# A change to a kernel

A Trainium2 kernel in Tile. Each change is traced through the code before it is run; then its result is given, and at the end why.

## The inputs

From the reference program:

~~~python
D_MODEL = 1024
BATCH = 1
SEQ = 256
DEPTH = 2
MEM_LEN = 256
BLOCK_Q = 128
H_A = 8
DH_A = 64
DC_A = 128
H_IDX = 8
DH_IDX = 64
TOPK_MAX = 256
H_SB = 8
DH_SB = 64
C_CONV = 512
CONV_W = 3
W_A = H_A * DH_A
W_SB = H_SB * DH_SB
W_BRANCH = 512
N_BRANCH = 3
H_X = 4
DH_X = 128
D_FF = 2816
N_BUCKETS = 32
MAX_DISTANCE = 128
DN_ALPHA = (2 * DEPTH) ** 0.25
DN_BETA = (8 * DEPTH) ** -0.25
LN_EPS = 1e-5
N_LN = 4
SPLITS = (W_A, DC_A, H_IDX * DH_IDX, DH_IDX, H_IDX, W_SB, W_SB, W_SB,
          C_CONV, C_CONV, C_CONV, D_MODEL, D_MODEL, D_MODEL)
P_TOTAL = sum(SPLITS)
GRID_W = 64
CTX_LEN = 256
N_EVEN = (DEPTH + 1) // 2
N_ODD = DEPTH // 2
MIX_WIDTH = D_MODEL
DA_HEADS = 4
DA_DK = 64
DA_DV = 2 * DA_DK
MLA_HEADS = 4
MLA_NOPE = 128
MLA_ROPE = 64
MLA_V = 128
MLA_Q_LORA = 256
MLA_KV_LORA = 128
EV_IN = 3 * DA_HEADS * 2 * DA_DK + MLA_Q_LORA + MLA_KV_LORA + MLA_ROPE
NA_HEADS = 16
NA_DH = 64
NA_KH = 8
NA_KW = 16
D_FF_2 = -(-8 * D_MODEL // (3 * 256)) * 256
Q_BLOCK = 128
def setup_inputs(seed=0):
    out = dict(first_inputs(seed))
    for name, value in second_inputs(seed + 1).items():
        if name != "x":
            out[name + "_2"] = value
    return out
def setup_inputs(seed=0):
    import zlib
    import numpy as np
    out = dict(_drawn_inputs(seed))
    spreads = {}
    factors = {'b_gate': 8.0,
     'kv_norm_g': 8.0,
     'rel_bias': 8.0,
     'norm_mix_g_2': 3.995,
     'da_q_g_2': 6.94,
     'da_k_g_2': 8.0,
     'da_lq1_2': 64.0,
     'da_lk1_2': 64.0,
     'da_lq2_2': 8.0,
     'da_lk2_2': 8.0,
     'da_out_g_2': 3.253,
     'mla_q_a_g_2': 8.0,
     'mla_kv_a_g_2': 8.0,
     'mla_q_g_2': 8.0,
     'mla_k_g_2': 8.0,
     'mla_kr_g_2': 8.0,
     'na_q_g_2': 8.0,
     'na_k_g_2': 8.0,
     'na_rpb_2': 6.785}
    for name, (base, spread) in spreads.items():
        noise = np.random.default_rng([zlib.crc32(name.encode()), seed]).standard_normal(out[name].shape)
        drawn = base * np.exp(spread * noise) if base else spread * noise
        out[name] = __import__('jax').numpy.asarray(drawn.astype(out[name].dtype))
    for name, factor in factors.items():
        out[name] = (out[name] * factor).astype(out[name].dtype)
    return out
~~~

## The kernel

This version passes the check below. Parts that the changes do not touch are left out, as marked.

~~~python
import math
from contextlib import ExitStack, nullcontext
import numpy as np
import concourse.bass as bass
import concourse.tile as tile
from concourse import mybir
from concourse._compat import with_exitstack
F32 = mybir.dt.float32
F32R = mybir.dt.float32r
I32 = mybir.dt.int32
AF = mybir.ActivationFunctionType
ALU = mybir.AluOpType
AX = mybir.AxisListType
PSUM = bass.MemoryType.PSUM
DRAM = bass.MemoryType.DRAM
P = 128
D = 1024
KT = D // P
T = 256
NT = T // P
DFF = 2816
FT = DFF // P
DEPTH = 2
ALPHA = float((2 * DEPTH) ** 0.25)
LN_EPS = 1e-5
EPS = 1e-6
NEG = -1e30
NONCAUSAL = -3.0e38
TAKEN = -3.4e38
IDX_SCALE = float(8 ** -0.5 * 64 ** -0.5)
UNIT = 2048
RSQRT_SCALE = 2.0 ** (-13 / 27)
RSQRT_SEED = 1597463007.0 + round(-13 / 27 * 2 ** 23) - 2.0 ** 31
class Split:
    def __init__(self, net, n):
        self.hs = [net.four(F32R) for _ in range(n // 4)]
        self.ls = [net.four(F32R) for _ in range(n // 4)]
    def h(self, k, c=slice(None)):
        return self.hs[k // 4][:, k % 4, c]
    def l(self, k, c=slice(None)):
        return self.ls[k // 4][:, k % 4, c]
    def put(self, net, i, c, y):
        net.split(self.hs[i][:, :, c], self.ls[i][:, :, c], y)
class Joint:
    def __init__(self, net):
        tile = lambda: net.k4(F32R).rearrange("p (s k t) -> p s k t", s=2, k=2)
        self.hs = [tile() for _ in range(KT // 2)]
        self.ls = [tile() for _ in range(KT // 2)]
    def h(self, k):
        return self.hs[k // 2][:, :, k % 2]
    def l(self, k):
        return self.ls[k // 2][:, :, k % 2]
class Stream:
    def __init__(self, joint, s):
        self.joint = joint
        self.s = s
    def h(self, k, c=slice(None)):
        return self.joint.hs[k // 2][:, self.s, k % 2, c]
    def l(self, k, c=slice(None)):
        return self.joint.ls[k // 2][:, self.s, k % 2, c]
    def put(self, net, i, c, y):
        for j in range(2):
            net.split(self.joint.hs[2 * i + j][:, self.s, :, c], self.joint.ls[2 * i + j][:, self.s, :, c],
                      y[:, 2 * j:2 * j + 2])
class Weights:
    def __init__(self, half, parts):
        self.half = half
        self.parts = parts
    def at(self, o, n):
        i, o = divmod(o, self.half)
        wh, wl = self.parts[i]
        return wh[:, o:o + n], wl[:, o:o + n]
class Net:
    def __init__(self, ctx, tc, I, out):
        self.tc = tc
        self.nc = tc.nc
        self.I = I
        self.out = out
        self.cp = ctx.enter_context(tc.tile_pool(name="cp", bufs=1))
        self.wp = ctx.enter_context(tc.tile_pool(name="wp", bufs=1))
        self.sp = ctx.enter_context(tc.tile_pool(name="sp", bufs=1))
        self.pp = ctx.enter_context(tc.tile_pool(name="pp", bufs=4, space=PSUM))
        self.dp = ctx.enter_context(tc.tile_pool(name="dp", bufs=1, space=DRAM))
        self.n = 0
        self.holds = [None]
        self.early = 0
        self.kinds = 0
        self.ended = []
    def t(self, shape, tag, bufs, dt=F32, pool=None):
        self.n += 1
        return (pool or self.sp).tile(shape, dt, tag=tag, name=f"{tag}_{self.n}", bufs=bufs)
    def const(self, shape, name, dt=F32):
        return self.cp.tile(shape, dt, tag=name, name=name, bufs=1)
    def k4(self, dt=F32):
        return self.t([P, 1024], "k4", 20, dt)
    def k2(self, dt=F32):
        return self.t([P, 512], "k2", 7, dt)
    def k1(self, dt=F32):
        return self.t([P, 256], "k1", 6, dt)
    def a2(self, dt=F32):
        return self.t([P, 512], "a2", 8, dt)
    def a1(self, dt=F32):
        return self.t([P, 256], "a1", 4, dt)
    def four(self, dt=F32):
        return self.k4(dt).rearrange("p (k t) -> p k t", k=4)
    def ps(self, tag="pa"):
        self.n += 1
        return self.pp.tile([P, 512], F32, tag=tag, name=f"{tag}_{self.n}", bufs=4)
    def pj(self):
        return self.ps("pj")
    def load(self, dst, src):
        self.nc.sync.dma_start(dst, src)
    def weight(self, src, n, amid=None):
        half = n // 2 if n > UNIT // 2 else n
        parts = []
        for o in range(0, n, half):
            wf = self.t([P, UNIT // 2], "wf", 3, pool=self.wp)[:, :half]
            if not amid:
                self.load(wf, src[:, o:o + half])
            wh = self.t([P, UNIT // 2], "wh", 6, F32R, pool=self.wp)[:, :half]
            wl = self.t([P, UNIT // 2], "wl", 5, F32R, pool=self.wp)[:, :half]
            if len(self.holds) > 1 and self.early == 0:
                self.holds.pop(0)
                self.early = 2
            self.early -= 1
            if amid:
                for i, c in enumerate((slice(0, half // 2), slice(half // 2, half))):
                    self.load(wf[:, c], src[:, o:o + half][:, c])
                    self.split(wh[:, c], wl[:, c], wf[:, c])
                    next(amid, None)
            else:
                with self.after(self.holds[0]):
                    self.split(wh, wl, wf)
            parts.append((wh, wl))
        return Weights(half, parts)
    def skew(self, units, *stages, step=None, ordered=False):
        vals = [None] * len(units)
        for t in range(len(units) + len(stages) - 1):
            for n, stage in enumerate(stages):
                if 0 <= t - n < len(units):
                    with self.after(self.mark if ordered else None):
                        vals[t - n] = stage(*units[t - n], vals[t - n])
                if n == 1 and step:
                    step(t)
    def split(self, h, l, x):
        self.nc.scalar.copy(h, x)
        self.nc.vector.tensor_tensor(l, x, h.bitcast(F32), ALU.subtract)
    def mm3(self, ps, sh, sl, mh, ml, start, stop):
        mm = self.nc.tensor.matmul
        mm(ps, sh, mh, start=start, stop=False)
        mm(ps, sh, ml, start=False, stop=False)
        self.mark = mm(ps, sl, mh, start=False, stop=stop).ins
    def colsA(self, ps, w, base, step, xs):
        m = ps.shape[0]
        for k in range(KT):
            wh, wl = w.at(base + k * step, m)
            self.mm3(ps, wh, wl, xs.h(k), xs.l(k), k == 0, k == KT - 1)
    def pair(self, src, xs):
        w = self.weight(src, UNIT)
        ps = self.pj()
        for c in range(2):
            self.colsA(ps[:, c * T:(c + 1) * T], w, c * KT * P, P, xs)
        return ps
    def groupB(self, src, width, streams, major=False, between=None):
        todo = [(s, tb) for s in range(len(streams)) for tb in range(NT)]
        w = [self.weight(src[0], 4 * width, between)]
        w.append(self.weight(src[1], 4 * width))
        banks = {}
        for u, (s, tb) in ([(u, x) for x in todo for u in range(2)] if major else
                           [(u, x) for u in range(2) for x in todo]):
            c = slice(tb * P, (tb + 1) * P)
            if u == 0:
                banks[s, tb] = self.pj()
            ps = banks[s, tb]
            for k in range(4):
                j = 4 * u + k
                wh, wl = w[u].at(k * width, width)
                self.mm3(ps[:, :width], streams[s].h(j, c), streams[s].l(j, c), wh, wl, j == 0, j == KT - 1)
            if u == 1:
                yield s, tb, ps
    def rsqrt(self, v, n):
        V = self.nc.vector
# ... lines 183 to 203 left out
    def warm(self, func, src):
        self.nc.scalar.activation(self.t([P, 1], "warm", 2), src[:, 0:1], func, scale=0.0)
    def transposes(self, blocks, tag="pa"):
        ps = self.ps(tag)
        for i, b in enumerate(blocks):
            self.nc.tensor.transpose(ps[:, i * P:(i + 1) * P], b, self.ident)
        return ps
    def layer_norm(self, x, tb, acc, scale, gb, eps, xs, after):
        nc = self.nc
        V = nc.vector
        r = x[tb]
        y = x[tb] = self.k4()
        halves = [slice(i * 512, (i + 1) * 512) for i in range(2)]
        rsum = self.t([P, 2], "rsum", 2)
        ss4 = self.t([P, 4], "ss", 2)
        ss, near = ss4[:, :3], ss4[:, 3:]
        for i, s in enumerate(halves):
            with self.after(after):
                V.scalar_tensor_tensor(r[:, s], r[:, s], scale, acc[i], ALU.mult, ALU.add, accum_out=rsum[:, i:i + 1])
            if i == 0:
                V.tensor_scalar(near, rsum[:, 0:1], -2.0 / D, None, ALU.mult)
            nc.scalar.activation(self.k2(), r[:, s], AF.Square, bias=near, accum_out=ss[:, i:i + 1])
        jk = self.t([P, 2], "jc", 2)
        both = self.t([P, 2], "nm", 2)
        nm, far = both[:, 0:1], both[:, 1:2]
        V.tensor_scalar(jk, rsum, -1.0 / D, 0.0, ALU.mult, ALU.add, accum_out=nm)
        V.tensor_tensor(far, nm, near, ALU.subtract)
        V.scalar_tensor_tensor(ss[:, 2:3], far, -float(D), far, ALU.mult, ALU.mult)
        V.scalar_tensor_tensor(y[:, halves[0]], r[:, halves[0]], nm, gb[0][:, halves[0]], ALU.add, ALU.mult)
        jk = self.t([P, 3], "jd", 2)
        ve = self.t([P, 1], "ve", 2)
        V.tensor_scalar(jk, ss, 1.0 / D, eps, ALU.mult, ALU.add, accum_out=ve)
        rs = self.rsqrt(ve, 1)
        c = slice(tb * P, (tb + 1) * P)
        for i, s in enumerate(halves):
            if i == 1:
                V.scalar_tensor_tensor(y[:, s], r[:, s], nm, gb[0][:, s], ALU.add, ALU.mult)
            z = V.scalar_tensor_tensor(y[:, s], y[:, s], rs, gb[1][:, s], ALU.mult, ALU.add)
            if xs is not None:
                ps = self.transposes([y[:, (4 * i + k) * P:(4 * i + k + 1) * P] for k in range(4)])
                xs.put(self, i, c, ps.rearrange("p (k t) -> p k t", k=4))
        return z.ins
    def after(self, ins):
        return nullcontext() if ins is None else self.tc.issue_after(ins)
    def held(self, holds):
        self.holds = [None, *holds]
        self.early = 2
    def load_split(self, src):
        xs = Split(self, KT)
        for i in range(2):
            f = self.four()
            self.load(f, src[:, 4 * i:4 * i + 4])
            self.split(xs.hs[i], xs.ls[i], f)
        return xs
    def ln_params(self, l, i):
        gb = [self.k4() for _ in range(2)]
        for j, nm in enumerate(("ln_g", "ln_b")):
            self.load(gb[j], self.I[nm][l, i:i + 1, :].broadcast_to((P, D)))
        return gb
    def post_ln(self, acc, x, scale, l, i, eps, want_xs=True):
        gb = self.ln_params(l, i)
        xs = Split(self, KT) if want_xs else None
        z, zs = None, []
        for tb in range(NT):
            z = self.layer_norm(x, tb, acc[tb], scale, gb, eps, xs, z)
            zs.append(z)
        self.held(zs)
        return xs
    def ffn_in(self, src, streams, between=None):
        nc = self.nc
        n = len(streams)
        gs = []
        def at(i, u):
            return gs[u][:, :, i] if n == 2 else gs[u // 2][:, 2 * u % 4:2 * u % 4 + 2]
        def more():
            gs.append(self.k4().rearrange("p (j s t) -> p j s t", j=2, s=2) if n == 2 else self.four())
        more()
        for s, tb, ps in self.groupB(src, 512, streams, True, between):
            a = self.k1()
            nc.scalar.activation(a, ps[:, :256], AF.Silu)
            nc.vector.tensor_tensor(a, a, ps[:, 256:], ALU.mult)
            pt = self.transposes([a[:, j * P:(j + 1) * P] for j in range(2)])
            nc.scalar.copy(at(s, 0)[:, :, tb * P:(tb + 1) * P], pt[:, :256].rearrange("p (j t) -> p j t", j=2))
        for j in range(2, FT):
            w = self.weight(src[j], UNIT)
            if not between or j > 9:
                self.mods(n)
            if j % (4 // n) == 0:
                more()
            if n == 2:
                ps, pb = self.pj(), self.ps()
                for c, p in enumerate((ps, pb)):
                    self.colsA(p, w, c * KT * P, P, streams[0].joint)
                a = self.k2()
                nc.scalar.activation(a, ps, AF.Silu)
                nc.vector.tensor_tensor(gs[j // 2][:, j % 2], a.rearrange("p (s t) -> p s t", s=2),
                                        pb.rearrange("p (s t) -> p s t", s=2), ALU.mult)
            else:
                ps = self.pj()
                for c in range(2):
                    self.colsA(ps[:, c * T:(c + 1) * T], w, c * KT * P, P, streams[0])
                a = self.k1()
                nc.scalar.activation(a, ps[:, :T], AF.Silu)
                nc.vector.tensor_tensor(gs[j // 4][:, j % 4], a, ps[:, T:], ALU.mult)
        return at
    def ffn_out(self, src, n, g, amid=iter(()), done=()):
        def part(i, u):
            gh = self.k2(F32R).rearrange("p (k t) -> p k t", k=2)
            gl = self.a2(F32R).rearrange("p (k t) -> p k t", k=2)
            self.split(gh, gl, g(i, u))
            return gh, gl
        return self.projB(src, n, FT, part, amid, done)
    def projB(self, src, n, nk, part, amid=iter(()), done=()):
        accs = [[[self.ps(tag) for _ in range(2)] for _ in range(NT)] for tag in ("pa", "pj")[:n]]
        nu = nk // 2
        tail = [[] for _ in range(n)]
        for u in range(nu):
            w = self.weight(src[u], UNIT)
            now = [part(i, u) for i in range(n)]
            next(amid, None)
            if nk == FT:
                self.mods(n)
            for i in range(n):
                unit = (*now[i], w)
                if u < nu - 2:
                    self.outB(accs[i], [unit], u == 0, False)
                else:
                    tail[i].append(unit)
        for _ in amid:
            pass
# ... lines 334 to 338 left out
    def outB(self, acc, units, first, last):
        n = 2 * len(units)
        for tb in range(NT):
            c = slice(tb * P, (tb + 1) * P)
            for k, nh in ([(k, nh) for nh in range(2) for k in range(n)] if last else
                          [(k, nh) for k in range(n) for nh in range(2)]):
                yh, yl, w = units[k // 2]
                wh, wl = w.at(k % 2 * D + nh * 512, 512)
                self.mm3(acc[tb][nh], yh[:, k % 2, c], yl[:, k % 2, c], wh, wl, first and k == 0, last and k == n - 1)
    def projS(self, src, ys, nk, amid=iter(())):
        def part(i, u):
            o = 2 * u % 4
            return ys[i].hs[u // 2][:, o:o + 2], ys[i].ls[u // 2][:, o:o + 2]
        return self.projB(src, len(ys), nk, part, amid)
    def softmax(self, ps, groups, scale, p):
        nc = self.nc
        V = nc.vector
# ... lines 356 to 367 left out
    def scale_groups(self, p, groups, sm):
        for i, (a, b) in enumerate(groups):
            self.nc.vector.tensor_scalar(p[:, a:b], p[:, a:b], sm[:, i:i + 1], None, ALU.mult)
    def constants(self):
        nc = self.nc
        I = self.I
# ... lines 374 to 379 left out
        ps = self.ps()
        nc.tensor.matmul(ps[:8, :384], rb, oh, start=True, stop=True)
        wv = self.k2()[:8, :384]
        nc.scalar.copy(wv, ps[:8, :384])
        dr = self.dp.tile([8, 384], F32, name="t5", tag="t5")
        self.load(dr, wv)
        self.t5dram = dr
    def mixer(self, l, xs):
        nc = self.nc
        V = nc.vector
        A = nc.scalar
        I = self.I
        mm = nc.tensor.matmul
        wA = I["mix_A"][l]
        G = [(0, P), (P, 3 * P)]
        vs = self.k4().rearrange("p (t d) -> p t d", t=NT)
        for _, tb, ps in self.groupB(I["mix_vs"][l], 512, [xs], True):
            A.copy(vs[:, tb], ps)
        ps = self.pair(wA[0], xs)
        ckr = self.k1()
        A.copy(ckr, ps[:, :T])
        ikT = self.k1()
        A.copy(ikT, ps[:, T:])
        self.warm(AF.Exp, ikT)
        wiw = self.weight(I["mix_iw"][l], 64)
        ps = self.pj()
# ... lines 406 to 408 left out
        ps = self.ps()
# ... lines 410 to 417 left out
        ps = self.transposes([ckr[:, tb * P:(tb + 1) * P] for tb in range(NT)])
# ... lines 419 to 429 left out
        ps = self.transposes([ckn[:, tb] for tb in range(NT)])
# ... lines 431 to 499 left out
        def gate():
            ps = self.pair(wA[15 + len(gates) // 2], xs)
            for c in range(2):
                n = len(gates)
                if n % 4 == 0:
                    gate.g4 = self.four()
                A.activation(gate.g4[:, n % 4], ps[:, c * T:(c + 1) * T], AF.Sigmoid, bias=bg[:, n % 3, n // 3:n // 3 + 1])
                gates.append(gate.g4[:, n % 4])
        def probabilities(bm):
            p = self.a2()
            sm = self.softmax(bm, G, 1.0, p)
            self.scale_groups(p, G, sm)
            return p
        def queries(kind, hp, _):
            if kind:
                return None
            ql = self.a2().rearrange("p (c t) -> p c t", c=2)
            banks = [self.ps() for _ in range(2)]
            for j in range(2):
                b = slice(64 * j, 64 * j + 64)
                mm(banks[j][:, :T], wuk[b, hp], qaT[b, hp], start=True, stop=True)
            for j in range(2):
                A.mul(ql[:, j], banks[j][:, :T], 0.125)
            return ql
# ... lines 524 to 554 left out
        def turned(kind, hp, ps):
            return [self.causalT(p) for p in ps]
# ... lines 557 to 570 left out
        def heads(kind, hp, ol):
            if kind:
                return
            ps = self.ps()
            for i in range(2):
                mm(ps[64 * i:64 * i + 64, :T], wuv[:, 2 * hp + i], ol[:, i], start=True, stop=True)
            self.split(ys[0].h(hp), ys[0].l(hp), ps[:, :T])
        between = {0: (conv, 0), 1: (conv, 1), 2: (conv, 2), 3: (conv, 3)}
        def aside(t):
            if t in between:
                between[t][0](*between[t][1:])
            elif t > 4:
                gate()
        self.skew([(kind, hp) for kind in range(2) for hp in range(4)], queries, weights, turned, values, heads, step=aside)
        merged = Split(self, KT)
        for j in range(KT):
# ... lines 587 to 591 left out
            for i in range(3):
                dst = ps[:, i * T:(i + 1) * T] if i < 2 else p2[:, :T]
                for k in range(4):
                    wh, wl = w.at((i * 4 + k) * P, P)
                    self.mm3(dst, wh, wl, ys[i].h(k), ys[i].l(k), k == 0, k == 3)
            m = [self.k1() for _ in range(3)]
            for i in range(3):
                V.tensor_tensor(m[i], gates[3 * j + i], ps[:, i * T:(i + 1) * T] if i < 2 else p2[:, :T], ALU.mult)
            V.tensor_tensor(m[0], m[0], m[1], ALU.add)
            V.tensor_tensor(m[0], m[0], m[2], ALU.add)
            self.split(merged.h(j), merged.l(j), m[0])
        self.warm(AF.Exp, gates[-1])
        return self.projS(I["w_mix_outB"][l], [merged], KT)[0]
    def causalT(self, p):
        ps = self.transposes([p[:, i * P:(i + 1) * P] for i in range(3)])
        pT = self.a2()
        self.nc.scalar.copy(pT[:, :384], ps[:, :384])
        return pT
    def causal_scores(self, q, k):
        mm = self.nc.tensor.matmul
        banks = [self.ps() for _ in range(2)]
        for qs, ks, cs in ((slice(0, P), slice(0, P), slice(0, P)), (slice(P, T), slice(0, T), slice(P, 384))):
            for i in range(2):
                b = slice(64 * i, 64 * i + 64)
                mm(banks[i][:, cs], q[b, qs], k[b, ks], start=True, stop=True)
        return banks
    def causal_pv(self, pss, vs, pTs):
        mm = self.nc.tensor.matmul
        for ps, v, pT in zip(pss, vs, pTs):
            mm(ps, v[0], pT[:, 0:T], start=True, stop=False)
        for ps, v, pT in zip(pss, vs, pTs):
            mm(ps[:, P:T], v[1], pT[:, T:384], start=False, stop=True)
    def mem_kv(self, l):
        A = self.nc.scalar
        I = self.I
        mem = self.load_split(I["memT"])
        kT = self.four()
        v = self.k4().rearrange("p (t d) -> p t d", t=NT)
        self.kv[l] = kT, v
        for u in range(2):
            ps = self.pair(I["xa_k"][l, u], mem)
            A.copy(kT[:, 2 * u:2 * u + 2], ps.rearrange("p (c t) -> p c t", c=2))
        for _, tb, ps in self.groupB(I["xa_v"][l], 512, [mem]):
            A.copy(v[:, tb], ps)
    def cross(self, l, xs):
        A = self.nc.scalar
        I = self.I
        mm = self.nc.tensor.matmul
        kT, v = self.kv[l]
        G = [(0, T), (T, 2 * T)]
        y = Split(self, 4)
        ps = []
        for _, tb, pq in self.groupB(I["xa_q"][l], 512, [xs], True):
# ... lines 645 to 649 left out
            for hp in range(2):
                bank = self.pj()
                for i in range(2):
                    h = 2 * hp + i
                    mm(bank[:, i * T:(i + 1) * T], qT[:, h * P:(h + 1) * P], kT[:, h], start=True, stop=True)
                p = self.a2()
                sm = self.softmax(bank, G, float(P ** -0.5), p)
                self.scale_groups(p, G, sm)
                ps.append(p)
        self.warm(AF.Silu, ps[3])
        w = [self.weight(I["xa_woB"][l][u], UNIT) for u in range(2)]
        accs = []
        for tb in range(NT):
            c = slice(tb * P, (tb + 1) * P)
            tag = "pj" if tb else "pa"
            po = self.ps(tag)
            for hp in range(2):
                p = ps[2 * tb + hp]
                pt = self.transposes([p[:, n * P:(n + 1) * P] for n in range(4)], tag)
                pT = self.a2()
                A.copy(pT, pt)
                for i in range(2):
                    h = 2 * hp + i
                    for kb in range(2):
                        mm(po[:, h * P:(h + 1) * P], v[:, kb, h * P:(h + 1) * P],
                           pT[:, (2 * i + kb) * P:(2 * i + kb + 1) * P], start=kb == 0, stop=kb == 1)
            y.put(self, 0, c, po.rearrange("p (h t) -> p h t", h=4))
            acc = [self.ps() for _ in range(2)]
            for nh in range(2):
                for k in range(4):
                    wh, wl = w[k // 2].at(k % 2 * D + nh * 512, 512)
                    self.mm3(acc[nh], y.h(k, c), y.l(k, c), wh, wl, k == 0, k == 3)
            accs.append(acc)
        return accs
    def first_block(self, dbg=None, depth=DEPTH):
        I = self.I
        xs = Split(self, KT)
        f = [self.four() for _ in range(2)]
        def load_x():
            for k, n in ((0, 2), (2, 2), (4, 4)):
                i, c = k // 4, slice(k % 4, k % 4 + n)
                self.load(f[i][:, c], I["xT"][:, k:k + n])
                self.split(xs.hs[i][:, c], xs.ls[i][:, c], f[i][:, c])
                yield
            self.load(self.ident, I["c_ident"])
        self.ident = self.const([P, P], "ident")
        between = load_x()
        next(between)
        self.zero = self.const([P, 1], "zero")
        self.nc.vector.memset(self.zero, 0.0)
        self.kv = {}
        for l in range(depth):
            g = self.ffn_in(I["ffn_w_inA"][l, 0], [xs], between if l == 0 else None)
            if l == 0:
                self.constants()
                x = [self.k4() for _ in range(NT)]
                for tb in range(NT):
                    self.load(x[tb], I["xN"][:, tb])
            (acc,) = self.ffn_out(I["ffn_w_outB"][l, 0], 1, g)
            xs = self.post_ln(acc, x, 2 * ALPHA, l, 0, 4 * LN_EPS)
            if dbg: dbg(f"x{l}0", x)
            acc = self.mixer(l, xs)
            self.mem_kv(l)
            xs = self.post_ln(acc, x, ALPHA, l, 1, LN_EPS)
            if dbg: dbg(f"x{l}1", x)
            acc = self.cross(l, xs)
            xs = self.post_ln(acc, x, ALPHA, l, 2, LN_EPS)
            if dbg: dbg(f"x{l}2", x)
            g = self.ffn_in(I["ffn_w_inA"][l, 1], [xs])
            (acc,) = self.ffn_out(I["ffn_w_outB"][l, 1], 1, g, self.second_params() if l == DEPTH - 1 else iter(()))
            xs = self.post_ln(acc, x, 2 * ALPHA, l, 3, 4 * LN_EPS, want_xs=l < DEPTH - 1)
            if dbg: dbg(f"x{l}3", x)
        return x
    def conditions(self):
        self.cond = self.const([P, 2, D], "cond")
        self.load(self.cond, self.I["cond"].rearrange("(o s) d -> o s d", o=1).broadcast_to((P, 2, D)))
        self.nc.scalar.activation(self.cond, self.cond, AF.Silu)
    def adaln(self):
        nc = self.nc
        V = nc.vector
        I = self.I
# ... lines 731 to 733 left out
        def fetch():
            if todo:
                l, n = todo.pop(0)
                w = self.t([P, D], "wa", 1, pool=self.wp)
                self.load(w, I["mod_wT"][l, n])
                ws.append((l, n, w))
        fetch()
        yield
        while ws:
            l, n, w = ws.pop(0)
            kind, k = divmod(n, KT)
            if n == 0:
# ... lines 746 to 749 left out
                self.load(ng, I["norm_gT"][l])
            streams = 2 if l == 0 or kind < 2 else 1
            for s in range(streams):
                junk = self.t([P, D], "k2", 7, mybir.dt.bfloat16)
                V.scalar_tensor_tensor(junk, w, 1.0, self.cond[:, s], ALU.mult, ALU.mult, accum_out=mod[:, n, s:s + 1])
                if s == streams - 1:
                    fetch()
                if k < KT - 1 or s < streams - 1:
                    yield
            if k == KT - 1:
                part = mod[:, kind * KT:(kind + 1) * KT, :streams]
                wide = lambda a: a.rearrange("p (k o) -> p k o", o=1).broadcast_to((P, KT, streams))
                V.tensor_tensor(part, part, wide(bias[:, kind * KT:(kind + 1) * KT]), ALU.add)
                if kind in (1, 4):
                    V.scalar_tensor_tensor(part, part, 1.0, wide(ng[:, kind // 3]), ALU.add, ALU.mult)
                self.kinds += 1
                if kind in (2, 5):
                    self.ended.append((l, kind))
                yield
    def mods(self, n):
        for _ in range(n):
            next(self.products, None)
    def until(self, thirds):
        while self.kinds < 2 * thirds:
            self.mods(1)
        while self.ended:
            l, kind = self.ended.pop(0)
            n = 2 if l == 0 else 1
            rows = n * KT
            pt = self.pj()
            self.nc.tensor.transpose(pt[:rows, :P], self.mod[l][:, kind * KT:(kind + 1) * KT, :n].rearrange("p k s -> p (k s)"), self.ident)
            row = self.k1()[:rows, :P]
            self.nc.scalar.copy(row, pt[:rows, :P])
            self.gates[l, kind] = self.dp.tile([rows, P], F32, name=f"gate{l}{kind}", tag=f"gate{l}{kind}")
            self.load(self.gates[l, kind], row)
    def modulated(self, x, mod, kind, s, xs=None):
        gen = self.modulating(x, mod, kind, s, xs)
        while True:
            try:
                next(gen)
            except StopIteration as end:
                return end.value
    def modulating(self, x, mod, kind, s, xs=None, aside=False):
        nc = self.nc
        V = nc.vector
        xs = xs or Split(self, KT)
        zs = []
        for tb in range(NT):
            ss = self.t([P, 1], "ve", 2)
            xn = self.k4()
            nc.scalar.activation(xn, x[tb], AF.Square, accum_out=ss)
            V.tensor_scalar(ss, ss, 1.0 / D, EPS, ALU.mult, ALU.add)
            rs = self.rsqrt(ss, 1)
            c = slice(tb * P, (tb + 1) * P)
            for i in range(2):
                e = slice(i * 512, (i + 1) * 512)
                z = V.tensor_scalar(xn[:, e], x[tb][:, e], rs, None, ALU.mult)
            yield
            for i in range(2):
                ps = self.transposes([xn[:, (4 * i + k) * P:(4 * i + k + 1) * P] for k in range(4)], "pj" if aside else "pa")
                y = self.k2().rearrange("p (k t) -> p k t", k=4)
                for k in range(4):
                    j = 4 * i + k
                    shift = mod[:, 3 * kind * KT + j, s:s + 1]
                    scale = mod[:, (3 * kind + 1) * KT + j, s:s + 1]
                    if k % 2:
                        V.tensor_scalar(y[:, k], ps[:, k * P:(k + 1) * P], scale, shift, ALU.mult, ALU.add)
                    else:
                        nc.scalar.activation(y[:, k], ps[:, k * P:(k + 1) * P], AF.Identity, bias=shift, scale=scale)
                xs.put(self, i, c, y)
            zs.append(z.ins)
            yield
        if not aside:
            self.held(zs)
        return xs
    def gated(self, x, acc, l, kind, s, out=None):
        V = self.nc.vector
        gate = self.k4()
        rows = self.gates[l, kind].rearrange("(o k s) c -> o s k c", o=1, k=KT)[:, s]
        self.load(gate.rearrange("p (k c) -> p k c", k=KT), rows.broadcast_to((P, KT, P)))
        for tb in range(NT):
            for nh in range(2):
                c = slice(nh * 512, (nh + 1) * 512)
                t = self.k2()
                V.tensor_tensor(t, acc[tb][nh], gate[:, c], ALU.mult)
# ... lines 835 to 837 left out
    def rms_scales(self, src, n, w, sq):
        V = self.nc.vector
        self.nc.scalar.activation(sq[:, :n * w], src, AF.Square)
        ss = self.t([P, 8], "ss8", 4)[:, :n]
        V.reduce_sum(ss, sq[:, :n * w].rearrange("p (h d) -> p h d", h=n), axis=AX.X)
        V.tensor_scalar(ss, ss, 1.0 / w, EPS, ALU.mult, ALU.add)
        return self.rsqrt(ss, n)
    def mul_heads(self, dst, src, rs, n, w):
        r3 = rs.rearrange("p (h o) -> p h o", o=1).broadcast_to((P, n, w))
        self.nc.vector.tensor_tensor(dst, src, r3, ALU.mult)
    def rope(self, dst, src, tab, n):
        V = self.nc.vector
# ... lines 850 to 860 left out
    def even_params(self):
        nc = self.nc
        V = nc.vector
        I = self.I
# ... lines 865 to 872 left out
        self.load(e["gT"], I["even_gT"])
        la = self.k1().rearrange("p (n d) -> p n d", n=4)
        for n, nm in enumerate(("da_lq1", "da_lk1", "da_lq2", "da_lk2")):
            self.load(la[:, n], I[nm].broadcast_to((P, 64)))
        lp = self.k1()[:, :128].rearrange("p (n d) -> p n d", n=2)
        V.tensor_tensor(lp[:, 0], la[:, 0], la[:, 1], ALU.mult)
        V.tensor_tensor(lp[:, 1], la[:, 2], la[:, 3], ALU.mult)
        ls = self.t([P, 2], "ls", 1)
        V.reduce_sum(ls, lp, axis=AX.X)
        nc.scalar.activation(ls, ls, AF.Exp)
        nl = self.t([P, 1], "nl", 1)
        V.tensor_tensor(nl, ls[:, 1:2], ls[:, 0:1], ALU.subtract)
        lam_init = 0.8 - 0.6 * math.exp(0.0)
        V.tensor_scalar(nl, nl, -lam_init, None, ALU.add)
# ... lines 887 to 905 left out
    def latent_block(self, o, ps, tb, isx, e):
        nc = self.nc
        V = nc.vector
        A = nc.scalar
        mm = nc.tensor.matmul
# ... lines 911 to 983 left out
    def even_project(self, streams, e):
        A = self.nc.scalar
        I = self.I
# ... lines 987 to 997 left out
        for s, tb, ps in self.groupB(I["ev_da"][2], 512, streams, True):
# ... lines 999 to 1024 left out
    def latent_attend(self, q, kv, y):
        A = self.nc.scalar
        mm = self.nc.tensor.matmul
# ... lines 1028 to 1030 left out
        def weights(h, tb):
            c = slice(tb * P, (tb + 1) * P)
            ps = self.pj()
            for j, k in enumerate(kv):
                mm(ps[:, j * T:(j + 1) * T], q["qnT"][:, h, c], k["knT"][:, h], start=True, stop=False)
                mm(ps[:, j * T:(j + 1) * T], q["qrT"][:, h // 2, c], k["krT"][:, h % 2], start=False, stop=True)
            p = self.k4()
            sm = self.softmax(ps, [(0, nk)], float(192 ** -0.5), p)
            self.scale_groups(p, [(0, nk)], sm)
            return p
        def values(h, tb, p):
            c = slice(tb * P, (tb + 1) * P)
            if tb == 0:
                po[h] = self.ps()
            pT = p[:, 512:]
            for i in range(nb):
                mm(po[h][:, c], kv[i // 2]["mv"][:, i % 2, h], pT[:, i * P:(i + 1) * P], start=i == 0, stop=i == nb - 1)
            if tb == NT - 1:
                A.copy(y[:, h], po[h][:, :T])
        return [((h, tb), nb, weights, values, None) for h in range(4) for tb in range(NT)]
    def diff_attend(self, q, kv, e, y):
        V = self.nc.vector
        A = self.nc.scalar
        mm = self.nc.tensor.matmul
# ... lines 1055 to 1073 left out
        def values(tb, h, a):
            if h == 0:
                po[tb] = self.ps()
            aT = a[:, 512:]
            for i in range(nb):
                mm(po[tb][:, h * P:(h + 1) * P], aT[:, i * P:(i + 1) * P], kv[i // 2]["dv"][:, i % 2, h * P:(h + 1) * P],
                   start=i == 0, stop=i == nb - 1)
        def norm(tb, h):
            if h == 3:
                c = slice(tb * P, (tb + 1) * P)
                on = self.k2().rearrange("p (h d) -> p h d", h=4)
                rs = self.rms_scales(po[tb], 4, P, self.k2())
                self.mul_heads(on, po[tb].rearrange("p (h d) -> p h d", h=4), rs, 4, P)
                pt = self.transposes([on[:, h] for h in range(4)])
                V.tensor_scalar(y[:, :, c], pt.rearrange("p (h t) -> p h t", h=4), e["gT"][:, 8:9], e["og"],
                                ALU.mult, ALU.mult)
        return [((tb, h), nb, weights, values, norm) for tb in range(NT) for h in range(4)]
    def attend(self, units):
        def turned(u, nb, w, v, n, p):
            pt = self.transposes([p[:, i * P:(i + 1) * P] for i in range(nb)])
            self.nc.scalar.copy(p[:, 512:512 + nb * P], pt[:, :nb * P])
            return p
        self.skew(units, lambda u, nb, w, v, n, _: w(*u), lambda u, nb, w, v, n, p: p, turned,
                  lambda u, nb, w, v, n, p: v(*u, p), lambda *_: None, lambda u, nb, w, v, n, _: n and n(*u))
    def odd_project(self, streams, g, half, o):
        A = self.nc.scalar
        I = self.I
# ... lines 1101 to 1116 left out
                    def turn(q=q, n=n, dst=o[s][nm, half][:, :, tb * P:(tb + 1) * P]):
                        pt = self.transposes([q[:, h * P:(h + 1) * P] for h in range(4)])
                        A.activation(dst, pt.rearrange("p (h t) -> p h t", h=4), AF.Copy, scale=g[:, n:n + 1])
                yield
    def odd_attention(self, streams, g):
        nc = self.nc
        V = nc.vector
        A = nc.scalar
        mm = nc.tensor.matmul
# ... lines 1126 to 1131 left out
        for _ in self.odd_project(streams, g, 0, kv):
# ... lines 1133 to 1135 left out
        def biases(hp):
            for h in (2 * hp, 2 * hp + 1):
                raw = self.k2()[:, :384]
                for rr in range(2):
                    src = bass.AP(tensor=rpb.tensor, offset=rpb.offset + h * 465 + (5 - rr) * 31 - 48,
                                  ap=[[1, 64], [31, 6], [1, 64]])
                    self.load(raw[rr * 64:rr * 64 + 64].rearrange("p (e k) -> p e k", e=6), src)
                bias[h] = self.k2()[:, :384]
                r3 = raw.rearrange("p (e k) -> p e k", e=6)
                nc.gpsimd.tensor_tensor(bias[h].rearrange("p (e k) -> p e k", e=6), r3[:, :, ::-1],
                                        cm.rearrange("p (e k) -> p e k", e=6), ALU.add)
# ... lines 1147 to 1170 left out
        def turned(hp, tb, p):
            pT = []
            for i in range(2):
                pt = self.transposes([p[i][:, n * P:(n + 1) * P] for n in range(4)])
                pT.append(self.a2())
                ends.append(A.copy(pT[i], pt).ins)
            return pT
# ... lines 1178 to 1196 left out
        out.hs = y[0].hs + y[1].hs
        out.ls = y[0].ls + y[1].ls
        return out
    def keep(self, name, x):
        kept = self.dp.tile([NT, P, D], F32, name=name, tag=name)
        for tb in range(NT):
            self.load(kept[tb], x[tb])
        return kept
    def back(self, kept):
        x = [self.k4() for _ in range(NT)]
        for tb in range(NT):
            self.load(x[tb], kept[tb])
        return x
    def context(self):
        ctx = [self.k4() for _ in range(NT)]
        for tb in range(NT):
            self.load(ctx[tb], self.I["ctxN"][:, tb])
        return ctx
    def second_params(self):
        self.until(1)
        yield
        e = self.even_params()
        yield
        self.even = e, (yield from self.modulating(self.context(), self.mod[0], 0, 1, aside=True))
    def second_block(self, x, dbg=None):
        I = self.I
        e, cs = self.even
        mod = self.mod[0]
        xs = self.modulated(x, mod, 0, 0)
        kept = self.keep("x0", x)
        lat, dif = self.even_project([cs, xs], e)
        ys = [[self.four() for _ in range(2)] for _ in range(2)]
        self.attend(self.latent_attend(lat[0], lat[:1], ys[1][1]) + self.diff_attend(dif[0], dif[:1], e, ys[1][0])
                    + self.diff_attend(dif[1], dif, e, ys[0][0]) + self.latent_attend(lat[1], lat, ys[0][1]))
        def part(i, u):
            yh = self.k2(F32R).rearrange("p (k t) -> p k t", k=2)
            yl = self.a2(F32R).rearrange("p (k t) -> p k t", k=2)
            o = 2 * u % 4
            self.split(yh, yl, ys[i][u // 2][:, o:o + 2])
            return yh, yl
        x = self.back(kept)
        ctx = self.context()
        hs = {}
        self.until(3)
        def then(x, s, kind, mod, xs=None):
            def step(acc):
                self.gated(x, acc, 0, kind, s)
                hs[s] = self.modulated(x, mod, kind == 2, s, xs)
            return step
        joint = Joint(self)
        self.projB(I["w2_outB"][0], 2, KT, part, done=(then(x, 0, 2, mod, Stream(joint, 0)), then(ctx, 1, 2, mod, Stream(joint, 1))))
        if dbg: dbg("x0a", x)
        if dbg: dbg("c0a", ctx)
        kept = self.keep("x1", x), self.keep("c1", ctx)
        g = self.ffn_in(I["ffn2_w_inA"][0], [hs[0], hs[1]])
        self.until(4)
        x, ctx = (self.back(k) for k in kept)
        mod = self.mod[1]
        self.ffn_out(I["ffn2_w_outB"][0], 2, g, done=(then(x, 0, 5, mod), then(ctx, 1, 5, mod)))
        if dbg: dbg("c0f", ctx)
        if dbg: dbg("x0f", x)
        xs, cs = hs[0], hs[1]
        ng = self.t([P, 2], "nag", 1)
        self.load(ng, I["na_gT"])
        self.nc.vector.tensor_scalar(ng[:, 0:1], ng[:, 0:1], 0.125, None, ALU.mult)
        kept = self.keep("x2", x)
        y = self.odd_attention([xs, cs], ng)
        self.until(6)
        x = self.back(kept)
        (ax,) = self.projS(I["w2_outB"][1], [y], KT)
        self.gated(x, ax, 1, 2, 0)
        if dbg: dbg("x1a", x)
        g = self.ffn_in(I["ffn2_w_inA"][1], [self.modulated(x, mod, 1, 0)])
        (ax,) = self.ffn_out(I["ffn2_w_outB"][1], 1, g)
        self.gated(x, ax, 1, 5, 0, self.out)
def _t5_bucket(n):
    n = np.maximum(n, 0)
    nf = np.maximum(n, 1).astype(np.float32)
    large = 16 + (np.log(nf / np.float32(16)) / np.float32(math.log(8.0)) * np.float32(16)).astype(np.int32)
    return np.where(n < 16, n, np.minimum(large, 31))
def _constants():
# ... lines 1278 to 1282 left out
    def lay(bad, fill):
        tri = np.where(bad, np.float32(fill), np.float32(0))
        return np.concatenate([tri, zero, tri], 1)
# ... lines 1286 to 1298 left out
    c["c_colmask"] = np.tile(np.where(bad, np.float32(NEG), np.float32(0)), (2, 6)).astype(np.float32)
    return c
def _units(w, width):
    k, c = w.shape
    n = max(width // P, 1)
    return (w.reshape(k // P, P, c // width, n, width // n).transpose(2, 1, 3, 0, 4)
            .reshape(c // width, P, k // P * width))
def _gated_units(w):
    w5 = w.reshape(KT, P, 2, FT, P)
    first = w5[:, :, :, :2].reshape(2, 4, P, 512).transpose(0, 2, 1, 3).reshape(2, P, UNIT)
    rest = w5[:, :, :, 2:].transpose(3, 1, 2, 0, 4).reshape(FT - 2, P, UNIT)
    return np.concatenate([first, rest])
def _rows(w, nk):
    k, c = w.shape
    return w.reshape(k // P // nk, nk, P, c).transpose(0, 2, 1, 3).reshape(k // P // nk, P, nk * c)
def _lay(i):
# ... lines 1315 to 1361 left out
    a["even_gT"] = ca(np.stack([i["mla_q_a_g_2"][0, :P], i["mla_q_a_g_2"][0, P:], i["mla_kv_a_g_2"][0], qg[:P],
                                np.tile(qg[P:], 2), i["mla_k_g_2"][0], np.tile(i["da_q_g_2"][0], 2),
                                np.tile(i["da_k_g_2"][0], 2), i["da_out_g_2"][0], i["da_out_g_2"][0]], 1))
# ... lines 1365 to 1368 left out
    a["na_gT"] = ca(np.stack([np.tile(i["na_q_g_2"][0], 2), np.tile(i["na_k_g_2"][0], 2)], 1))
# ... lines 1370 to 1372 left out
def tile_two_blocks(ctx: ExitStack, tc: tile.TileContext, args, out):
    net = Net(ctx, tc, args, out)
    net.mod, net.gates = {}, {}
    net.products = net.adaln()
    net.second_block(net.first_block())
def kernel(**inputs):
# ... lines 1379 to 1384 left out
    for name, a in _lay(inputs).items():
        arrays[f"in_{name}_dram"] = a
        args[name] = nc.dram_tensor(f"in_{name}_dram", a.shape, _mybir.dt.from_np(a.dtype), kind="ExternalInput").ap()
    out = nc.dram_tensor("out_0_dram", (T, D), F32, kind="ExternalOutput").ap()
# ... lines 1389 to 1393 left out
~~~

## The check

Each version is built for the chip and then run in the instruction-level simulator with its race detector on. The run must end, and the outputs must be finite and agree with the reference within bounds. A version can fail by a data race, a semaphore race, a deadlock, NaN or inf, wrong values, a read of memory that it has not written, or a refusal by the build. The simulator fills memory that was never written with NaN and refuses most reads of bytes that still belong to an earlier tile. Tile gives a tile its slot at its first write; tiles of one tag take their slots in the order in which the code first writes them, while other ready work may be reordered; a deadlock over slots is found when the kernel is built.

## Change 1, to the kernel above

~~~diff
--- before.py
+++ after.py
@@ -50,6 +50,19 @@
         return self.hs[k // 2][:, :, k % 2]
     def l(self, k):
         return self.ls[k // 2][:, :, k % 2]
+class Sides:
+    def __init__(self, net):
+        self.hl = [net.k4(F32R).rearrange("p (s k t) -> p s k t", s=2, k=2) for _ in range(KT // 2)]
+    def h(self, k, c=slice(None)):
+        return self.hl[k // 2][:, 0, k % 2, c]
+    def l(self, k, c=slice(None)):
+        return self.hl[k // 2][:, 1, k % 2, c]
+    def both(self, k):
+        return self.hl[k // 2][:, :, k % 2]
+    def put(self, net, i, c, y):
+        for j in range(2):
+            t = self.hl[2 * i + j]
+            net.split(t[:, 0, :, c], t[:, 1, :, c], y[:, 2 * j:2 * j + 2])
 class Stream:
     def __init__(self, joint, s):
         self.joint = joint
@@ -155,6 +168,12 @@
         for k in range(KT):
             wh, wl = w.at(base + k * step, m)
             self.mm3(ps, wh, wl, xs.h(k), xs.l(k), k == 0, k == KT - 1)
+    def colsD(self, ps, w, base, xs):
+        mm = self.nc.tensor.matmul
+        for k in range(KT):
+            wh, wl = w.at(base + k * P, P)
+            mm(ps.rearrange("p (s t) -> p s t", s=2), wh, xs.both(k), start=k == 0, stop=False)
+            self.mark = mm(ps[:, :T], wl, xs.h(k), start=False, stop=k == KT - 1).ins
     def pair(self, src, xs):
         w = self.weight(src, UNIT)
         ps = self.pj()
@@ -249,11 +268,11 @@
         self.holds = [None, *holds]
         self.early = 2
     def load_split(self, src):
-        xs = Split(self, KT)
+        xs = Sides(self)
         for i in range(2):
             f = self.four()
             self.load(f, src[:, 4 * i:4 * i + 4])
-            self.split(xs.hs[i], xs.ls[i], f)
+            xs.put(self, i, slice(None), f)
         return xs
     def ln_params(self, l, i):
         gb = [self.k4() for _ in range(2)]
@@ -262,7 +281,7 @@
         return gb
     def post_ln(self, acc, x, scale, l, i, eps, want_xs=True):
         gb = self.ln_params(l, i)
-        xs = Split(self, KT) if want_xs else None
+        xs = Sides(self) if want_xs else None
         z, zs = None, []
         for tb in range(NT):
             z = self.layer_norm(x, tb, acc[tb], scale, gb, eps, xs, z)
@@ -299,12 +318,14 @@
                 nc.vector.tensor_tensor(gs[j // 2][:, j % 2], a.rearrange("p (s t) -> p s t", s=2),
                                         pb.rearrange("p (s t) -> p s t", s=2), ALU.mult)
             else:
-                ps = self.pj()
+                ab = []
                 for c in range(2):
-                    self.colsA(ps[:, c * T:(c + 1) * T], w, c * KT * P, P, streams[0])
-                a = self.k1()
-                nc.scalar.activation(a, ps[:, :T], AF.Silu)
-                nc.vector.tensor_tensor(gs[j // 4][:, j % 4], a, ps[:, T:], ALU.mult)
+                    ps = self.ps() if c else self.pj()
+                    self.colsD(ps, w, c * KT * P, streams[0])
+                    ab.append(self.k1())
+                    nc.vector.tensor_tensor(ab[c], ps[:, :T], ps[:, T:], ALU.add)
+                nc.scalar.activation(ab[0], ab[0], AF.Silu)
+                nc.gpsimd.tensor_tensor(gs[j // 4][:, j % 4], ab[0], ab[1], ALU.mult)
         return at
     def ffn_out(self, src, n, g, amid=iter(()), done=()):
         def part(i, u):
@@ -683,13 +704,14 @@
         return accs
     def first_block(self, dbg=None, depth=DEPTH):
         I = self.I
-        xs = Split(self, KT)
+        xs = Sides(self)
         f = [self.four() for _ in range(2)]
         def load_x():
             for k, n in ((0, 2), (2, 2), (4, 4)):
                 i, c = k // 4, slice(k % 4, k % 4 + n)
                 self.load(f[i][:, c], I["xT"][:, k:k + n])
-                self.split(xs.hs[i][:, c], xs.ls[i][:, c], f[i][:, c])
+                for j in range(k // 2, (k + n) // 2):
+                    self.split(xs.hl[j][:, 0], xs.hl[j][:, 1], f[i][:, 2 * j % 4:2 * j % 4 + 2])
                 yield
             self.load(self.ident, I["c_ident"])
         self.ident = self.const([P, P], "ident")
@@ -792,7 +814,7 @@
     def modulating(self, x, mod, kind, s, xs=None, aside=False):
         nc = self.nc
         V = nc.vector
-        xs = xs or Split(self, KT)
+        xs = xs or Sides(self)
         zs = []
         for tb in range(NT):
             ss = self.t([P, 1], "ve", 2)
~~~

### Trace

1. The diff, hunk by hunk.
 - `class Sides` is new: four `k4` tiles viewed as `p (s k t)`, where side 0 is high and side 1 is low. Methods are `h`, `l`, `both` and `put`.
 - `colsD` is new: two matmuls per `k`, one 512 columns wide over a whole bank and one over `ps[:, :T]`.
 - `load_split`, `post_ln` and `modulating` now build `Sides` instead of `Split`, and `load_split` uses `put`.
 - `ffn_in`, one-stream branch: one `pj` bank and one `pa` bank, two `k1` tiles, a VectorE add of both halves of each bank, Silu in place, and a product on GpSimd.
 - `first_block`: `xs = Sides(self)`, and `load_x` writes `xs.hl[j]` in pairs.

2. Layout of `Sides`. A `k4` tile has 1024 fp32 columns per partition. With s=2 and k=2, t is 256, so element (s,k,t) sits at 512s+256k+t. `both(k)` is `hl[k//2][:, :, k % 2]`, shape [128, 2, 256], with steps 512 and 1. The partition comes only from dim 0. For k=5 it is tile 2, columns 256..511 for high and 768..1023 for low. `h(5)` and `l(5)` name the same ranges, so the names agree.

3. Who writes those bytes in `load_x`?
 - Trip k=0, n=2 gives `range(0, 1)`: tile 0 from `f[0][:, 0:2]`.
 - Trip k=2 gives j=1: tile 1 from `f[0][:, 2:4]`.
 - Trip k=4, n=4 gives j=2 and 3: 2·2%4 = 0 takes `f[1][:, 0:2]`, and 2·3%4 = 2 takes `f[1][:, 2:4]`.
 All eight k are written, high and low. `groupB` reaches k=0..3 in its first unit and 4..7 in its second. `next(between)` makes the first load. The two halves of the first weight call step the generator four times through `next(amid, None)`, so all writes are traced before the matmuls.

4. `put` with i=1, c=128:256: j=0 takes tile 2 and `y[:, 0:2]`, j=1 takes tile 3 and `y[:, 2:4]`. The split is ScalarE copy then VectorE subtract. From `layer_norm`, `y` is one PSUM tile and `h` is in SBUF, so that subtract has a single PSUM input. Legal.

5. Does any reader still ask a `Sides` for `.hs` or `.ls`? `projS` reads `ys[i].hs`, called with `merged` and with the odd attention's `y`. `merged` is still a `Split`, and the end of `odd_attention` joins `y[0].hs + y[1].hs` from its own outputs. `cross` keeps `y = Split(self, 4)`. `pair` and `groupB` use only `h` and `l`. The two-stream `ffn_in` takes `streams[0].joint`, and there `then(..., Stream(joint, 0))` still passes a stream. The bodies of `even_project`, parts of `mixer` and `odd_project` are partly left out and are not guessed at.

6. `k4` slots. A `Split(self, 8)` takes 2+2 tiles and `Sides` takes 4, so the tag's population is equal. In `layer_norm` the first half touches two tiles and the second half two more, as before. No new slot pressure shows.

7. `colsD` accumulation. For k=0 the first matmul has `start=True` over all 512 columns of the bank: wh·xh goes to 0..255 and wh·xl to 256..511. The next adds wl·xh to 0..255 with `start=False`. For k=7 the 512-wide matmul has `stop=False`, and only the low half gets `stop=True`. Does the high half stay unusable? The PSUM page of the Trainium skill says the last-matmul flag has no observable effect, and each later matmul finds its bits set and adds. Only one group lives in the bank. 512 fp32 columns is exactly one bank, so the width is legal. The sum of the two halves is wh·xh + wl·xh + wh·xl, which is what `mm3` computed.

8. `k1` and PSUM tags. Each trip writes two `k1` tiles of six, and both are freed by the GpSimd product. `pj` and `pa` each have four slots and each trip takes one of each. `mods(n)` uses `k2`. Every accessor of a bank is the matmul chain and the one VectorE add, ordered by Tile. No cycle appears.

9. GpSimd operand check: `nc.gpsimd.tensor_tensor(gs[j // 4][:, j % 4], ab[0], ab[1], ALU.mult)` has all three operands in SBUF. PSUM is not touched. Legal. The in-place `Silu` on `ab[0]` reads and writes the same elements on ScalarE and is harmless.

10. The VectorE add: `nc.vector.tensor_tensor(ab[c], ps[:, :T], ps[:, T:], ALU.add)`. Where are its inputs? `ps` is `self.pj()` for c=0 and `self.ps()` for c=1, both from the pool with `space=PSUM`. Both tensor inputs are therefore in PSUM. The PSUM page of the Trainium skill allows a VectorE instruction at most one tensor input from PSUM, and on trn2 the second is read as zeros. Neither input is a pointer scalar, and the instruction is not one of the match pairs that are exempt.

11. Do the lines that were there before ever need this? The old branch multiplied `a` in SBUF by `ps[:, T:]`. The two-stream branch multiplies `a` by `pb`, with `a` in SBUF. `layer_norm` pairs `r` in SBUF with `acc[i]`. `gated` pairs `acc` with `gate` in SBUF. Each printed two-input instruction has one PSUM input, so the new add is the first of its kind.

12. Consequence. The instruction is emitted for j=2 in the first `ffn_in`, on every schedule, and for twenty trips of each one-stream call. An operand combination that the hardware rules forbid is known statically, from two tile spaces, so a build check can reject it. If nothing rejected it, the chip's behaviour would drop wh·xl from both factors, a loss of the low part of x; the values would stay finite and be off by roughly the rounding of x to float32r, which may or may not cross the bound.

13. Weighing. Layout, writers, accumulation, slots and the GpSimd product all close. The one fault is the two-PSUM-input add from step 10, certain on every schedule and met when the instruction is built, before any run. The forecast is a refusal by the build for an illegal operand pair; second to it come wrong values through a zero-read second operand, then a pass if neither builder nor simulator holds the rule.

Verdict before the run: the build refuses it (chance of passing: 17 in 100).

### Result

The version was refused by the build.

~~~text
AssertionError: tensor_tensor: in0 and in1 cannot both be in PSUM; an instruction reads at most one non-scalar input from PSUM (copy one to SBUF first)
  line 1412, in kernel: tile_two_blocks(tc, args, out)
  line 1399, in tile_two_blocks: net.second_block(net.first_block())
  line 724, in first_block: g = self.ffn_in(I["ffn_w_inA"][l, 0], [xs], between if l == 0 else None)
  line 326, in ffn_in: nc.vector.tensor_tensor(ab[c], ps[:, :T], ps[:, T:], ALU.add)
~~~

## Trying a fix

Step 10 found this fault: the message's `in0` and `in1` are `ps[:, :T]` and `ps[:, T:]` of the add at line 326, both in PSUM. A repair can bring one half through SBUF first; `ab[c]` is already there for it.

~~~diff
--- before.py
+++ after.py
@@ -324,5 +324,6 @@
                     self.colsD(ps, w, c * KT * P, streams[0])
                     ab.append(self.k1())
-                    nc.vector.tensor_tensor(ab[c], ps[:, :T], ps[:, T:], ALU.add)
+                    nc.scalar.copy(ab[c], ps[:, T:])
+                    nc.vector.tensor_tensor(ab[c], ab[c], ps[:, :T], ALU.add)
                 nc.scalar.activation(ab[0], ab[0], AF.Silu)
                 nc.gpsimd.tensor_tensor(gs[j // 4][:, j % 4], ab[0], ab[1], ALU.mult)
~~~

The copy puts the high half into `ab[c]`, so the add reads one SBUF input and one PSUM input, and writes in place element by element. No tile is added: `k1`, `pj` and `pa` keep their counts. The remaining risks are faults that the refusal hid: the high half never gets `stop=True`, though `causal_pv` already reads columns left that way, and left-out readers may still ask a `Sides` for `hs`. Both weigh little against a pass. Chance of passing: 84 in 100.

The patched version passed the check.

The run confirms that the add with both inputs in PSUM was the only fault this check met, and hidden trouble with `stop` or `hs` did not show; the patched version was not run on a chip. The patch cures the fault for one more ScalarE copy per bank, and no other printed place needs it. "`causal_pv` already reads columns" is false: it only issues matmuls, leaving columns 0 to 127 without `stop=True`.

## Why change 1 failed

The deciding rule is that a VectorE instruction takes at most one non-scalar input from PSUM; the builder asserts it while the call is being made, before any scheduling, and the Trainium skill's PSUM page states it too. Before the change the branch was protected because `mm3` summed all three products into the same columns and Silu put its result in SBUF, so the multiply read PSUM once.

On a chip. The build refuses this version, so no program exists and nothing reaches a chip.

The trace in hindsight. The forecast was right, and by the true cause. Step 10 decided it: it traced both inputs to the PSUM pool and applied the one-input rule; step 12 placed the first occurrence at j=2 of the first `ffn_in`.

Step 11 is false in "Each printed two-input instruction has one PSUM input". `V.tensor_tensor(m[0], m[0], m[1], ALU.add)` has none; the true statement is at most one.

The result settles the doubt of steps 12 and 13 whether the builder holds the rule. The layout, accumulation and slot findings of steps 2 to 9 were not run in the refused version; the patched version keeps that code and passed as a whole. Step 5 left partly printed bodies such as `even_project` open, and that pass answers them for this check.

To carry over. When a change joins two matmul results in one VectorE instruction, check the memory of both tensor inputs. At most one non-scalar input may be in PSUM, whether the two lie in one bank or in two. Bring the other through SBUF first, or let the matmuls sum into the same columns as `mm3` does.
